# A change to a kernel

A Trainium2 kernel in Tile. Each change is traced through the code before it is run; then its result is given, and at the end why.

## The inputs

From the reference program:

~~~python
D_MODEL = 1024
BATCH = 1
SEQ = 512
DEPTH = 2
HEAD_DIM = 64
MIX_WIDTH = D_MODEL
FOURIER_WIDTH = MIX_WIDTH // 2
N_HEADS = (MIX_WIDTH - FOURIER_WIDTH) // HEAD_DIM
N_KV_HEADS = 2
KV_GROUP = N_HEADS // N_KV_HEADS
WINDOW = 128
BLOCK = 128
ROPE_THETA = 10000.0
D_FF = 2816
CONV_WIDTH = 3
EPS = 1e-6
Q_COLS = N_HEADS * HEAD_DIM
KV_COLS = N_KV_HEADS * HEAD_DIM
IN_COLS = FOURIER_WIDTH + Q_COLS + 2 * KV_COLS
kernel_name = "hybrid_fourier_swa_convffn_encoder"
_drawn_inputs = setup_inputs
def setup_inputs(seed: int = 0) -> dict:
    key = jax.random.key(seed)
    ks = jax.random.split(key, 16)
    f32 = jnp.float32
    res_scale = (2.0 * DEPTH) ** -0.5
    def nrm(k, shape, scale):
        return jax.random.normal(k, shape, f32) * scale
    return {
        "x": nrm(ks[0], (BATCH, SEQ, D_MODEL), 1.0),
        "norm1": 1.0 + nrm(ks[1], (DEPTH, D_MODEL), 0.02),
        "w_in": nrm(ks[2], (DEPTH, D_MODEL, IN_COLS), D_MODEL ** -0.5),
        "w_fourier": nrm(ks[3], (DEPTH, FOURIER_WIDTH, FOURIER_WIDTH), FOURIER_WIDTH ** -0.5),
        "b_fourier": nrm(ks[4], (DEPTH, FOURIER_WIDTH), 0.02),
        "q_norm": 1.0 + nrm(ks[5], (DEPTH, HEAD_DIM), 0.02),
        "k_norm": 1.0 + nrm(ks[6], (DEPTH, HEAD_DIM), 0.02),
        "sink": nrm(ks[7], (DEPTH, N_HEADS), 0.5),
        "g_fourier_out": 1.0 + nrm(ks[8], (DEPTH, FOURIER_WIDTH), 0.02),
        "g_attn_out": 1.0 + nrm(ks[9], (DEPTH, Q_COLS), 0.02),
        "w_o": nrm(ks[10], (DEPTH, MIX_WIDTH, D_MODEL), MIX_WIDTH ** -0.5 * res_scale),
        "norm2": 1.0 + nrm(ks[11], (DEPTH, D_MODEL), 0.02),
        "w_up": nrm(ks[12], (DEPTH, D_MODEL, 2 * D_FF), D_MODEL ** -0.5),
        "conv_w": nrm(ks[13], (DEPTH, CONV_WIDTH, 2 * D_FF), CONV_WIDTH ** -0.5),
        "conv_b": nrm(ks[14], (DEPTH, 2 * D_FF), 0.02),
        "w_down": nrm(ks[15], (DEPTH, D_FF, D_MODEL), D_FF ** -0.5 * res_scale),
    }
def setup_inputs(seed=0):
    import zlib
    import numpy as np
    out = dict(_drawn_inputs(seed))
    spreads = {}
    factors = {'norm1': 3.169,
     'b_fourier': 3.3,
     'q_norm': 6.724,
     'k_norm': 7.362,
     'sink': 8.0,
     'g_fourier_out': 6.714,
     'g_attn_out': 5.834,
     'norm2': 5.515,
     'conv_b': 5.217}
    for name, (base, spread) in spreads.items():
        noise = np.random.default_rng([zlib.crc32(name.encode()), seed]).standard_normal(out[name].shape)
        drawn = base * np.exp(spread * noise) if base else spread * noise
        out[name] = __import__('jax').numpy.asarray(drawn.astype(out[name].dtype))
    for name, factor in factors.items():
        out[name] = (out[name] * factor).astype(out[name].dtype)
    return out
~~~

## The kernel

This version passes the check below.

~~~python
import math
from contextlib import nullcontext
import concourse.bass as bass
import concourse.tile as tile
from concourse import mybir
from concourse.masks import make_identity
F32 = mybir.dt.float32
F32R = mybir.dt.float32r
I32 = mybir.dt.int32
AF = mybir.ActivationFunctionType
ALU = mybir.AluOpType
AX = mybir.AxisListType
PSUM = bass.MemoryType.PSUM
P = 128
D = 1024
S = 512
L = 2
HD = 64
NH = 8
NKV = 2
KT = D // P
NB = S // P
FW = 512
NF = FW // P
DFF = 2816
FT = DFF // P
EPS = 1e-6
NEG = -1.0e30
NWARM = 10
RATE, STEP0 = 1, 12
FFN_BANKS = ("mm", "mm", "mm", "av", "sc", "sc")
HALVES = [(0, 11), (11, 11)]
def encoder_kernel(tc, t):
    nc = tc.nc
    ctxs = []
    def pool(**kw):
        cm = tc.tile_pool(**kw)
        ctxs.append(cm)
        return cm.__enter__()
    cp = pool(name="const", bufs=1)
    wp = pool(name="weights", bufs=3)
    tp = pool(name="temps", bufs=2)
    sp = pool(name="small", bufs=2)
    ps = pool(name="psum", bufs=2, space=PSUM)
    dp = pool(name="scratch", bufs=1, space=bass.MemoryType.DRAM)
    uid = [0]
    nps = [0]
    def nm(s):
        uid[0] += 1
        return f"{s}_{uid[0]}"
    def f(x):
        return x.bitcast(F32)
    BANKS = {"mm": 3, "sc": 2, "tp": 2, "av": 1}
    TEMPS = {"act": (1024, 8), "m4": (1024, 5), "slab": (1024, 4), "pT": (2560, 2),
             "tA": (512, 5), "tF": (512, 6)}
    def psum(tag="mm"):
        return ps.tile([P, 512], F32, tag=tag, name=nm("ps"), bufs=BANKS[tag])
    def temp(n, tag, dt=F32):
        size, bufs = TEMPS[tag]
        return tp.tile([P, size], dt, tag=tag, name=nm(tag), bufs=bufs)[:, :n]
    def pair(tag, n=512):
        return temp(2 * n, tag, F32R).rearrange("p (s q) -> p s q", s=2)
    def act(out, in_, func=AF.Copy, **kw):
        return nc.scalar.activation(out, in_, func, **kw)
    def tt(out, a, b, op, eng=None):
        return (eng or nc.vector).tensor_tensor(out, a, b, op=op)
    def stt(out, a, s, b, op0, op1):
        return nc.vector.scalar_tensor_tensor(out=out, in0=a, scalar=s, in1=b, op0=op0, op1=op1)
    def split(hi, lo, src, scale=None, eng=None):
        if scale is None:
            act(hi, src)
            tt(lo, src, f(hi), ALU.subtract, eng)
        else:
            act(hi, src, scale=scale)
            stt(lo, src, scale, f(hi), ALU.mult, ALU.subtract)
    def mm3(out, a, b, start, stop, after=None, **kw):
        with tc.issue_after(after) if after is not None else nullcontext():
            nc.tensor.matmul(out, a[0], b[0], start=start, stop=False, **kw)
            nc.tensor.matmul(out, a[1], b[0], start=False, stop=False, **kw)
            nc.tensor.matmul(out, a[0], b[1], start=False, stop=stop, **kw)
    def wtile():
        return wp.tile([P, 1024], F32, tag="wraw", name=nm("wraw"))
    def wload(src, n):
        raw = wtile()
        nc.sync.dma_start(raw[:, :n], src)
        return raw[:, :n]
    def wsplit(raw, eng=None, hi_eng=None):
        hi = wp.tile([P, 512], F32R, tag="whi", name=nm("whi"), bufs=5)
        lo = wp.tile([P, 512], F32R, tag="wlo", name=nm("wlo"), bufs=5)
        n = raw.shape[-1]
        if hi_eng is None:
            act(hi[:, :n], raw)
        else:
            hi_eng.tensor_copy(hi[:, :n], raw)
        tt(lo[:, :n], raw, f(hi)[:, :n], ALU.subtract, eng)
        return hi, lo
    def wchunks(src, n, step=512, eng=None):
        raw = wload(src, n)
        return [wsplit(raw[:, c:min(c + step, n)], eng) for c in range(0, n, step)]
    kept = {}
    def presplit(l):
        late = []
        def keep(key, src):
            n = src.shape[-1]
            two = [temp(n, "tA", F32R) for _ in range(2)]
            split(two[0], two[1], src)
            kept[key] = [dp.tile([P, n], F32, tag=f"{key}{s}", name=nm("kept")) for s in range(2)]
            store()
            late.append(lambda: [nc.sync.dma_start(o, f(z)) for o, z in zip(kept[key], two)])
        def store():
            while late:
                late.pop()()
        def cols(src, n, step):
            def load():
                raw = temp(1024, "m4")
                nc.sync.dma_start(raw[:, :n], src)
                return [raw[:, c:c + step] for c in range(0, n, step)]
            return load
        def wu(kk):
            raw = load_wu(l, kk, temp(1024, "m4"))
            return [raw[:, :512], raw[:, 512:]]
        jobs = []
        for grp in (1, 0):
            for kk in range(KT // 2):
                jobs.append((cols(t["w_qkv"][l, grp, kk], 768, 384), [f"qkv{grp}{2 * kk + i}" for i in range(2)]))
        for kk in range(KT // 2):
            jobs.append((lambda kk=kk: wu(kk), [f"u{2 * kk + i}" for i in range(2)]))
        for j in range(NF):
            jobs.append((lambda j=j: [load_wf(l, j, temp(1024, "m4"))], [f"f{j}"]))
        for half in range(2):
            for mp in range(KT // 2):
                jobs.append((cols(t["w_o"][l, half, :, mp * 1024:(mp + 1) * 1024], 1024, 512),
                             [f"o{half}{2 * mp + i}" for i in range(2)]))
        got = jobs[0][0]()
        for n, (_, keys) in enumerate(jobs):
            for i, key in enumerate(keys):
                keep(key, fold_w(got[i]) if key[0] == "f" else got[i])
                if i == len(keys) - 1 and n + 1 < len(jobs):
                    got = jobs[n + 1][0]()
                yield
        store()
        while True:
            yield
    def fetch(key, n=512):
        w = [wp.tile([P, 512], F32R, tag=z, name=nm(z), bufs=5) for z in ("whi", "wlo")]
        for o, z in zip(w, kept[key]):
            nc.sync.dma_start(f(o)[:, :n], z)
        return w
    def rsqrt(ssq, n, inv, tag, bufs=2):
        v, r, q = [sp.tile([P, n], F32, tag=tag + z, name=nm(tag + z), bufs=bufs) for z in "vrq"]
        it = sp.tile([P, n], I32, tag=tag + "i", name=nm(tag + "i"), bufs=bufs)
        nc.vector.tensor_scalar(v, ssq, inv, EPS, op0=ALU.mult, op1=ALU.add)
        nc.vector.tensor_scalar(it, v.bitcast(I32), 1, None, op0=ALU.logical_shift_right)
        nc.vector.tensor_scalar(r.bitcast(I32), it, -1, float(0x5F3759DF), op0=ALU.mult, op1=ALU.add)
        for _ in range(3):
            tt(q, r, r, ALU.mult)
            stt(q, q, -0.5, v, ALU.mult, ALU.mult)
            stt(r, q, 1.5, r, ALU.add, ALU.mult)
        return r
    def col_rstd(acc, inv, tag="tp"):
        pt = psum(tag)
        for b in range(NB):
            nc.tensor.matmul(pt[:, 2 * b:2 * b + 2], acc[:, b * P:(b + 1) * P], ones2, start=True, stop=True)
        return rsqrt(pt[:, 0:2 * NB:2], NB, inv, "n")
    def row_rstd(r, tag="tp"):
        pt = psum(tag)
        for b in range(NB):
            nc.tensor.matmul(pt[:, b * P:(b + 1) * P], r[:, b:b + 1].to_broadcast([P, P]), ident, start=True, stop=True)
        rb = cp.tile([P, 512], F32, tag="rb", name=nm("rb"), bufs=2)
        act(rb, pt)
        return rb
    pa = cp.tile([P, 72], F32, tag="pa", name="pa")
    nc.sync.dma_start(pa, t["pa"])
    x = [cp.tile([P, 512], F32, tag=f"x{k}", name=f"x{k}") for k in range(KT)]
    first_w = []
    for k in range(KT):
        nc.sync.dma_start(x[k], t["xT"][k])
        if k % 2 == 0 and k < 6:
            first_w.append(wload(t["w_qkv"][0, 1, k // 2], 768))
    pb = cp.tile([P, 1248], F32, tag="pb", name="pb")
    nc.sync.dma_start(pb, t["pb"])
    pos = [0]
    def cut(src, *shape):
        n = math.prod(shape)
        v = src[:, pos[0]:pos[0] + n]
        pos[0] += n
        d = " ".join("abc"[:len(shape)])
        return v.rearrange(f"p ({d}) -> p {d}", **dict(zip("abc", shape)))
    g1, g2 = cut(pa, L, KT), cut(pa, L, KT)
    gF, gA, bF = cut(pa, L, NF), cut(pa, L, NF), cut(pa, L, NF)
    sink = cut(pa, L, NH)
    pos[0] = 0
    cw, cb = cut(pb, L, 3, 2 * FT), cut(pb, L, 2 * FT)
    qkg = cut(pb, L, 4, HD)
    mask = cut(pb, 3 * P)
    zero = temp(512, "tF")
    nc.vector.memset(zero, 0.0)
    warm = temp(512, "tF", F32R)
    act(warm, zero)
    wps = psum("sc")
    for _ in range(NWARM):
        nc.tensor.matmul(wps, warm[:, :P], warm, start=True, stop=True)
    ident = cp.tile([P, P], F32, tag="ident", name="ident")
    make_identity(nc, ident)
    ones2 = cp.tile([P, 2], F32, tag="ones2", name="ones2")
    nc.vector.memset(ones2, 1.0)
    nsink = cp.tile([P, L, NH], F32, tag="nsink", name="nsink")
    nc.vector.tensor_scalar(nsink, sink, -1.0, None, op0=ALU.mult)
    vz = [cp.tile([P, NB, 320], F32R, tag=f"vz{s}", name=f"vz{s}") for s in range(2)]
    for s in range(2):
        nc.gpsimd.memset(f(vz[s]), 0.0)
    tab = []
    altr = cp.tile([1, 258], F32R, tag="altr", name="altr")
    def load_tables():
        rows = t["dft"].rearrange("i p c -> (i p) c")[:, 257:]
        for i in range(2):
            raw = wtile()
            nc.sync.dma_start(raw[:, :257], t["dft"][i, :, :257])
            if i == 0:
                nc.gpsimd.memset(raw[:1, 257:512], 0.0)
                nc.sync.dma_start(raw[1:16, 257:512], rows[:15])
                nc.sync.dma_start(raw[16:, 257:512], rows[15:P - 1])
            else:
                nc.sync.dma_start(raw[:, 257:512], rows[P - 1:2 * P - 1])
            th = cp.tile([P, 512], F32R, tag=f"th{i}", name=f"th{i}")
            tl = cp.tile([P, 512], F32R, tag=f"tl{i}", name=f"tl{i}")
            split(th, tl, raw[:, :512])
            tab.append((th, tl))
        for i in range(2):
            two = []
            for s, z in enumerate(tab[i]):
                o = cp.tile([P, 512], F32R, tag=f"t{s}{i + 2}", name=f"t{s}{i + 2}")
                act(o[:, 0::2], f(z)[:, 0::2])
                act(o[:, 1::2], f(z)[:, 1::2], scale=-1.0)
                two.append(o)
            tab.append(two)
        alt = wtile()[:1, :258]
        nc.sync.dma_start(alt, t["alt"])
        act(altr, alt)
    def add_square(acc, src, first, tag="tF"):
        if first:
            act(acc, src, AF.Square)
        else:
            sq = temp(512, tag)
            act(sq, src, AF.Square)
            tt(acc, acc, sq, ALU.add)
    def norm_tile(k, g, acc):
        a = pair("act")
        split(a[:, 0, :], a[:, 1, :], x[k], scale=g[:, k:k + 1])
        add_square(acc, x[k], k == 0)
        return a
    def accum(tag="acc"):
        return cp.tile([P, 512], F32, tag=tag, name=nm(tag), bufs=1)
    def fold(dst, src, scale):
        up = temp(256, "tF")
        act(up[:, :255], src[:, 257:512], scale=scale)
        nc.vector.tensor_scalar(dst[:, 0:257:256], src[:, 0:257:256], scale, None, op0=ALU.mult)
        stt(dst[:, 1:256], src[:, 1:256], scale, up[:, 254::-1], ALU.mult, ALU.add)
        stt(dst[:, 257:512], src[:, 1:256], scale, up[:, 254::-1], ALU.mult, ALU.subtract)
    def load_wf(l, j, raw=None):
        raw = wtile() if raw is None else raw
        nc.sync.dma_start(raw[:, :512].rearrange("p (z c) -> p z c", z=2),
                          t["w_fold"][l, j].rearrange("p (z c) -> p z c", z=2)[:, :, :256])
        return raw
    def fold_w(raw):
        w = raw[:, 512:]
        tt(w[:, :256], raw[:, :256], raw[:, 256:512], ALU.add)
        tt(w[:, 256:], raw[:, :256], raw[:, 256:512], ALU.subtract)
        nc.vector.memset(w[:1, 256:384], 0.0)
        return w
    def load_wu(l, kk, raw=None):
        raw = wtile() if raw is None else raw
        nc.sync.dma_start(raw.rearrange("p (k c) -> p k c", k=2),
                          t["w_in"][l, 2 * kk * P:2 * (kk + 1) * P, 0:FW].rearrange("(k p) c -> p k c", p=P))
        return raw
    acc = accum()
    xg = [norm_tile(k, g1[:, 0, :], acc) for k in range(KT)]
    for l in range(L):
        r1 = col_rstd(acc, 1.0 / D)
        qraw = {}
        for grp in (1, 0):
            pq = [psum(("mm", "mm", "mm", "av")[b] if grp else ("sc", "sc", "tp", "tp")[b]) for b in range(NB)]
            for kk in range(KT // 2):
                if not l:
                    raw = first_w.pop(0) if first_w else wload(t["w_qkv"][l, grp, kk], 768)
                for k in (2 * kk, 2 * kk + 1):
                    if l:
                        w = fetch(f"qkv{grp}{k}", 384)
                    else:
                        w = wsplit(raw[:, (k % 2) * 384:(k % 2 + 1) * 384], hi_eng=nc.vector if grp == 1 else None)
                    for b in range(NB):
                        mm3(pq[b][:, :384], [xg[k][:, s, b * P:(b + 1) * P] for s in range(2)],
                            [w[s][:, :384] for s in range(2)], k == 0, k == KT - 1)
            z = temp(1536, "pT").rearrange("p (b c) -> p b c", b=NB)
            n = 256 if grp else 384
            for b in range(NB):
                act(z[:, b, :n], pq[b][:, :n], scale=r1[:, b:b + 1])
                if grp:
                    o = [vz[s][:, b, 64:320].rearrange("p (g d) -> p g d", g=2)[:, :, :64] for s in range(2)]
                    split(o[0], o[1], pq[b][:, 256:384].rearrange("p (g d) -> p g d", g=2), scale=r1[:, b:b + 1])
            for i in range(n // P):
                qraw[(3 if i == 0 else "k") if grp else i] = z[:, :, i * P:(i + 1) * P].rearrange("p b (h d) -> p b h d", h=2)
        if l == 0:
            load_tables()
        pu = [psum("mm" if b < 3 else "av") for b in range(NB)]
        for kk in range(KT // 2):
            raw = None if l else load_wu(l, kk)
            for k in (2 * kk, 2 * kk + 1):
                w = fetch(f"u{k}") if l else wsplit(raw[:, (k % 2) * 512:(k % 2 + 1) * 512])
                for b in range(NB):
                    mm3(pu[b], [xg[k][:, s, b * P:(b + 1) * P] for s in range(2)], w, k == 0, k == KT - 1)
        ub = []
        for b in range(NB):
            uf = temp(512, "tF")
            fold(uf, pu[b], r1[:, b:b + 1])
            a = pair("act")
            split(a[:, 0, :], a[:, 1, :], uf)
            ub.append(a)
        ra = sp.tile([P, 4, NB, HD], F32, tag="ropetab", name=nm("ropetab"), bufs=1)
        nc.sync.dma_start(ra, t["rope"])
        for i in range(4):
            tt(ra[:, i], ra[:, i], qkg[:, l, i, None, :].to_broadcast([P, NB, HD]), ALU.mult)
        ropeA, ropeB = (ra[:, 0], ra[:, 2]), (ra[:, 1], ra[:, 3])
        dims = dict(b=NB, h=2)
        shape = [P, NB, 2, HD]
        def prep(us):
            n = len(us)
            ssq = sp.tile([P, n, NB, 2], F32, tag=f"qkssq{n}", name=nm("qkssq"), bufs=1)
            t12 = []
            for i, u in enumerate(us):
                two = temp(1024, "slab").rearrange("p (z b h d) -> p z b h d", z=2, **dims)
                act(two[:, 1], qraw[u], AF.Square)
                nc.vector.tensor_reduce(out=ssq[:, i], in_=two[:, 1], axis=AX.X, op=ALU.add)
                t12.append(two)
            r = rsqrt(ssq.rearrange("p n b h -> p (n b h)"), n * NB * 2, 1.0 / HD, f"qk{n}", 1)
            r = r.rearrange("p (n b h) -> p n b h", n=n, h=2)
            out = []
            for i, u in enumerate(us):
                t1, t2 = t12[i][:, 0], t12[i][:, 1]
                isk = u == "k"
                tt(t1, qraw[u], r[:, i, :, :, None].to_broadcast(shape), ALU.mult)
                for z in range(2):
                    d0, d1 = z * 32, 32 - z * 32
                    tt(t2[:, :, :, d0:d0 + 32], t1[:, :, :, d1:d1 + 32],
                       ropeB[isk][:, :, None, d0:d0 + 32].to_broadcast([P, NB, 2, 32]), ALU.mult)
                tt(t1, t1, ropeA[isk][:, :, None, :].to_broadcast(shape), ALU.mult)
                tt(t1, t1, t2, ALU.add)
                if isk:
                    kss = []
                    for h in range(2):
                        ks = temp(1024, "m4", F32R).rearrange("p (b s c d) -> p b s c d", b=NB, s=2, c=2)
                        split(ks[:, :, 0], ks[:, :, 1], t1[:, :, h, None, :].to_broadcast([P, NB, 2, HD]))
                        kss.append(ks)
                    out.append(kss)
                    continue
                qs = temp(1024, "m4", F32R).rearrange("p (b h s d) -> p b h s d", s=2, **dims)
                split(qs[:, :, :, 0, :], qs[:, :, :, 1, :], t1)
                out.append(qs)
            return out
        def turn_q(qs, tag):
            o = pair(tag)
            for h in range(2):
                pt = psum("tp")
                for b in range(NB):
                    nc.tensor.transpose(pt[:, b * P:(b + 1) * P], f(qs[:, b, h].rearrange("p s d -> p (s d)")), ident)
                act(o[:, h, :], pt)
            return o
        def turn_k(kss):
            o = [pair("m4") for _ in range(NKV)]
            for h in range(2):
                for s in range(2):
                    pt = psum("tp")
                    for b in range(NB):
                        nc.tensor.transpose(pt[:, b * P:(b + 1) * P],
                                            f(kss[h][:, b, s].rearrange("p c d -> p (c d)")), ident)
                    act(o[h][:, s, :], pt)
            return o
        accA = accum()
        off = [0, 2, 5, 8]
        steps = []
        ya = {}
        def attention(p, first_pair):
            g = p // 2
            py = psum("av")
            first = True
            for e in range(2):
                h = 2 * p + e
                nmax, den = [sp.tile([P, NB], F32, tag=z, name=nm(z), bufs=3) for z in ("nmax", "den")]
                pT = temp(2560, "pT", F32R).rearrange("p (s b q) -> p s b q", s=2, q=P)
                for i in range(NB):
                    j0, j1 = max(0, i - 1), min(NB - 1, i + 1)
                    n = (j1 - j0 + 1) * P
                    m0 = P if i == 0 else 0
                    sc = psum("sc")
                    for s in range(2):
                        nc.tensor.matmul(sc[:, :n], qT[p][:, e, i * P:(i + 1) * P], kT[g][:, s, j0 * P:(j1 + 1) * P],
                                         start=s == 0, stop=s == 1)
                    pr = temp(385, "tA")
                    nc.gpsimd.tensor_copy(pr[:, n:n + 1], nsink[:, l, h:h + 1])
                    nc.vector.tensor_tensor_reduce(
                        out=pr[:, :n], in0=sc[:, :n], in1=mask[:, m0:m0 + n], scale=-1.0 / math.sqrt(HD),
                        scalar=nsink[:, l, h:h + 1], op0=ALU.add, op1=ALU.min, accum_out=nmax[:, i:i + 1])
                    act(pr[:, :n + 1], pr[:, :n + 1], AF.Exp, scale=-1.0, bias=nmax[:, i:i + 1], accum_out=den[:, i:i + 1])
                    nc.vector.reciprocal(den[:, i:i + 1], den[:, i:i + 1])
                    nc.gpsimd.tensor_scalar(pr[:, :n], pr[:, :n], den[:, i:i + 1], 1.0, op0=ALU.mult, op1=ALU.mult)
                    pp = psum("tp")
                    for j in range(n // P):
                        tr = nc.tensor.transpose(pp[:, j * P:(j + 1) * P], pr[:, j * P:(j + 1) * P], ident)
                    steps.append(tr.ins)
                    o = pT[:, :, off[i]:off[i] + n // P, :].rearrange("p s b q -> p s (b q)")
                    split(o[:, 0, :], o[:, 1, :], pp[:, :n])
                c0 = 128 * g + 64 * (1 - e)
                for j in range(NB):
                    i0, i1 = max(0, j - 1), min(NB - 1, j + 1)
                    st = off[i0] + j - max(0, i0 - 1)
                    rhs = [pT[:, s, st:st + 2 * (i1 - i0) + 1:2, :] for s in range(2)]
                    lhs = [vz[s][:, j, c0:c0 + P] for s in range(2)]
                    mm3(py[:, i0 * P:(i1 + 1) * P], lhs, rhs, first, e == 1 and j == NB - 1, skip_group_check=True)
                    first = False
            ya[p] = pair("act")
            split(ya[p][:, 0, :], ya[p][:, 1, :], py, scale=gA[:, l, p:p + 1])
            add_square(accA, py, first_pair)
        kss, qs3 = prep(("k", 3))
        kT = turn_k(kss)
        qT = {3: turn_q(qs3, "m4")}
        for p, qs in enumerate(prep((0, 1, 2))):
            qT[p] = turn_q(qs, "act")
        attention(3, True)
        for p in range(3):
            attention(p, False)
        def tail_out(pe, scale):
            b = tp.tile([1, 2, 258], F32R, tag="tail", name=nm("tail"), bufs=1)
            split(b[:, 0, :], b[:, 1, :], pe[2][:1, :258], scale=scale)
            return b
        def stage_out(pe, po, scale):
            tiles = []
            for m in range(2):
                a = pair("slab")
                split(a[:, 0, :257], a[:, 1, :257], pe[m][:, :257], scale=scale)
                split(a[:, 0, 257:], a[:, 1, 257:], po[:, m * 256 + 1:(m + 1) * 256], scale=scale)
                tiles.append(a)
            return tiles, tail_out(pe, scale)
        pe = [psum(), psum()]
        po = psum()
        pe.append(psum())
        for m, (c0, c1) in enumerate(((0, 128), (128, 256), (256, 257))):
            for b in range(NB):
                mm3(pe[m][:c1 - c0, :258], [ub[b][:, s, c0:c1] for s in range(2)], [z[:, 0:258] for z in tab[b]],
                    b == 0, b == NB - 1)
        for m in range(2):
            for b in range(NB):
                mm3(po[:, m * 256:(m + 1) * 256], [ub[b][:, s, 256 + m * P:384 + m * P] for s in range(2)],
                    [z[:, 256:512] for z in tab[b]], m == 0 and b == 0, b == NB - 1, skip_group_check=True)
        ue, ut = stage_out(pe, po, 1.0)
        pe = [psum(), psum()]
        po = psum()
        pe.append(psum())
        for m, (c0, c1) in enumerate(((0, 128), (128, 256), (256, 257))):
            o = pe[m][:c1 - c0, :258]
            for i in range(2):
                mm3(o, [z[:, c0:c1] for z in tab[i]], [ue[i][:, s, 0:258] for s in range(2)], i == 0, False)
            for s in range(2):
                nc.tensor.matmul(o, altr[:, c0:c1], ut[:, s, :], start=False, stop=s == 1)
        for m in range(2):
            for i in range(2):
                mm3(po[:, m * 256:(m + 1) * 256], [z[:, 256 + m * P:384 + m * P] for z in tab[i]],
                    [ue[i][:, s, 256:512] for s in range(2)], m == 0 and i == 0, i == 1, skip_group_check=True)
        ue, ut = stage_out(pe, po, 1.0 / 512.0)
        accF = accum("accF")
        yf = []
        for j in range(NF):
            pu = psum()
            pv = psum()
            c0, c1 = j * P, (j + 1) * P
            wtr = sp.tile([1, P], F32, tag="wtr", name=nm("wtr"), bufs=1)
            nc.sync.dma_start(wtr, t["w_fourier"][l, 256:257, c0:c1])
            wt = sp.tile([1, 2, P], F32R, tag="wt", name=nm("wt"), bufs=1)
            split(wt[:, 0, :], wt[:, 1, :], wtr)
            w = fetch(f"f{j}") if l else wsplit(fold_w(load_wf(l, j)))
            wsum = [[z[:, i * P:(i + 1) * P] for z in w] for i in range(4)]
            for i in range(2):
                mm3(pu[:, :258], wsum[i], [ue[i][:, s, 0:258] for s in range(2)], i == 0, False)
            mm3(pu[:, :258], [wt[:, s, :] for s in range(2)], [ut[:, s, :] for s in range(2)], False, True)
            for i in range(2):
                mm3(pv[:, :256], wsum[2 + i], [ue[i][:, s, 256:512] for s in range(2)], i == 0, i == 1)
            u = temp(258, "tF")
            act(u, pu[:, :258], AF.Identity, bias=bF[:, l, j:j + 1])
            y = temp(512, "tF")
            nc.vector.tensor_copy(y[:, 0:257:256], u[:, 0:257:256])
            tt(y[:, 1:256], u[:, 1:256], pv[:, 1:256], ALU.subtract)
            tt(y[:, 511:256:-1], u[:, 1:256], pv[:, 1:256], ALU.add)
            add_square(accF, y, j == 0)
            yf.append(y)
        rbF = row_rstd(col_rstd(accF, 1.0 / FW, "mm"), "mm")
        ys = []
        for j in range(NF):
            stt(yf[j], yf[j], gF[:, l, j:j + 1], rbF, ALU.mult, ALU.mult)
            a = pair("slab")
            split(a[:, 0, :], a[:, 1, :], yf[j])
            ys.append(a)
        nfill = [0]
        def proj(order, src, w, tag):
            o = psum(tag)
            for i, k in enumerate(order):
                after = None
                if src is ys:
                    after = steps[min(STEP0 + nfill[0] // RATE, 31)]
                    nfill[0] += 1
                mm3(o, [z[:, k * P:(k + 1) * P] for z in w], [src[k][:, s, :] for s in range(2)], i == 0, i == NF - 1, after)
            return o
        def wo(half, mp):
            if l:
                return [fetch(f"o{half}{2 * mp + i}") for i in range(2)]
            return wchunks(t["w_o"][l, half, :, mp * 1024:(mp + 1) * 1024], 1024)
        for mp in range(KT // 2):
            for i, w in enumerate(wo(0, mp)):
                m = 2 * mp + i
                tt(x[m], x[m], proj((0, 1, 2, 3), ys, w, "mm"), ALU.add)
        rbA = row_rstd(col_rstd(accA, 1.0 / FW))
        acc2 = accum()
        h2 = []
        for mp in range(KT // 2):
            for i, w in enumerate(wo(1, mp)):
                m = 2 * mp + i
                o = proj((3, 0, 1, 2), ya, w, ("mm", "mm", "mm", "av", "sc", "sc", "mm", "mm")[m])
                ts = temp(512, "tF")
                tt(ts, o, rbA, ALU.mult)
                tt(x[m], x[m], ts, ALU.add)
                h2.append(norm_tile(m, g2[:, l, :], acc2))
        rb2 = row_rstd(col_rstd(acc2, 1.0 / D))
        acc = accum()
        ahead = presplit(l + 1) if l < L - 1 else iter(lambda: 0, 1)
        for f0, nf in HALVES:
            gu = []
            for fi in range(f0, f0 + nf):
                ys_ = []
                n = fi - f0
                for z in range(2):
                    m = fi + z * FT
                    w = wchunks(t["w_up"][l, m], 1024)
                    nps[0] += 1
                    o = psum(FFN_BANKS[nps[0] % len(FFN_BANKS)])
                    for k in range(KT):
                        mm3(o, [q[:, (k % 4) * P:(k % 4 + 1) * P] for q in w[k // 4]], [h2[k][:, s, :] for s in range(2)],
                            k == 0, k == KT - 1)
                    u = temp(512, "tF")
                    tt(u, o, rb2, ALU.mult)
                    y = temp(512, "tF")
                    act(y, u, AF.Identity, scale=cw[:, l, 1, m:m + 1], bias=cb[:, l, m:m + 1])
                    stt(y[:, 1:], u[:, :-1], cw[:, l, 0, m:m + 1], y[:, 1:], ALU.mult, ALU.add)
                    stt(y[:, :-1], u[:, 1:], cw[:, l, 2, m:m + 1], y[:, :-1], ALU.mult, ALU.add)
                    ys_.append(y)
                    if (2 * n + z) % 3 == 2:
                        next(ahead)
                act(ys_[0], ys_[0], AF.Silu)
                tt(ys_[0], ys_[0], ys_[1], ALU.mult, nc.gpsimd if l else nc.vector)
                if n < 4:
                    a = pair("slab")
                elif n < 8:
                    if n % 2 == 0:
                        two = temp(2048, "pT", F32R).rearrange("p (n s q) -> p n s q", n=2, s=2)
                    a = two[:, n % 2]
                else:
                    a = pair("m4")
                split(a[:, 0, :], a[:, 1, :], ys_[0])
                gu.append(a)
            nxt = []
            for m in range(KT):
                next(ahead)
                next(ahead)
                w = []
                for c in range(0, nf, 8):
                    n = min(8, nf - c)
                    w += wchunks(t["w_down"][l, m, :, (f0 + c) * P:(f0 + c + n) * P], n * P)
                end = l == L - 1 and f0 + nf == FT
                nh = 2 if end and m == KT - 1 else 1
                for h in range(nh):
                    q0, q1 = h * S // nh, (h + 1) * S // nh
                    nps[0] += 1
                    o = psum(FFN_BANKS[nps[0] % len(FFN_BANKS)])[:, q0:q1]
                    for k in range(nf):
                        mm3(o, [z[:, (k % 4) * P:(k % 4 + 1) * P] for z in w[k // 4]],
                            [gu[k][:, s, q0:q1] for s in range(2)], k == 0, k == nf - 1)
                    tt(x[m][:, q0:q1], x[m][:, q0:q1], o, ALU.add)
                    if end:
                        nc.sync.dma_start(t["out"][m, :, q0:q1], x[m][:, q0:q1])
                if l < L - 1 and f0 + nf == FT:
                    nxt.append(norm_tile(m, g1[:, l + 1, :], acc))
            xg = nxt
    for cm in reversed(ctxs):
        cm.__exit__(None, None, None)
def _layout(inp):
    import numpy as np
    f32 = np.float32
    a = {k: np.asarray(v) for k, v in inp.items()}
    o = {}
    o["xT"] = a["x"][0].T.reshape(KT, P, S)
    def cols(v, n):
        return v.reshape(L, n, P).transpose(2, 0, 1)
    qn, kn = a["q_norm"], a["k_norm"]
    sw = lambda v: np.concatenate([v[:, HD // 2:], v[:, :HD // 2]], axis=1)
    inv_freq = 1.0 / (10000.0 ** (np.arange(0, HD, 2, dtype=f32) / f32(HD)))
    ang = np.arange(S, dtype=f32)[:, None] * inv_freq.astype(f32)[None, :]
    c, s = np.cos(ang), np.sin(ang)
    blk = lambda v: v.reshape(NB, P, HD).transpose(1, 0, 2)
    q, k = np.arange(P)[:, None], np.arange(P)[None, :]
    def pack(*vs):
        return np.concatenate([v.reshape(P, -1) for v in vs], axis=1)
    o["pa"] = pack(
        cols(a["norm1"], KT), cols(a["norm2"], KT), cols(a["g_fourier_out"], NF), cols(a["g_attn_out"], NF),
        cols(a["b_fourier"], NF), np.broadcast_to(a["sink"][None], (P, L, NH)))
    o["pb"] = pack(
        a["conv_w"].reshape(L, 3, 2 * FT, P).transpose(3, 0, 1, 2), cols(a["conv_b"], 2 * FT),
        np.broadcast_to(np.stack([qn, sw(qn), kn, sw(kn)], axis=1)[None], (P, L, 4, HD)),
        np.concatenate([np.where(k >= q, 0.0, NEG), np.zeros((P, P)), np.where(k <= q, 0.0, NEG)], axis=1))
    o["rope"] = np.stack([blk(np.concatenate(z, axis=1)) for z in ((c, c), (-s, s), (c, c), (-s, s))], axis=1)
    o["w_in"] = a["w_in"]
    o["w_fourier"] = a["w_fourier"]
    wf = a["w_fourier"]
    fold = np.zeros((L, 4, P, 2, FW), f32)
    for i in range(2):
        fold[:, i, :, 0] = wf[:, i * P:(i + 1) * P]
        r = FW - (i * P + np.arange(P))
        ok = r < FW
        fold[:, i, ok, 1] = wf[:, r[ok]]
        r = 1 + i * P + np.arange(P)
        ok = r < FW // 2
        fold[:, 2 + i, ok, 0] = wf[:, r[ok]]
        fold[:, 2 + i, ok, 1] = wf[:, FW - r[ok]]
    o["w_fold"] = fold.reshape(L, 4, P, 2, NF, P).transpose(0, 4, 2, 3, 1, 5).reshape(L, NF, P, 2 * FW)
    o["w_o"] = a["w_o"].reshape(L, 2, NF, P, KT, P).transpose(0, 1, 3, 4, 2, 5).reshape(L, 2, P, KT * NF * P)
    wq = a["w_in"][:, :, FW:].reshape(L, KT // 2, 2, P, 2, 384)
    o["w_qkv"] = wq.transpose(0, 4, 1, 3, 2, 5).reshape(L, 2, KT // 2, P, 768)
    o["w_up"] = a["w_up"].reshape(L, KT, P, 2 * FT, P).transpose(0, 3, 2, 1, 4).reshape(L, 2 * FT, P, KT * P)
    o["w_down"] = a["w_down"].reshape(L, FT, P, KT, P).transpose(0, 3, 2, 1, 4).reshape(L, KT, P, FT * P)
    dft = np.zeros((2, P, 512))
    r = np.arange(256)[:, None]
    dft[:, :, 0:257] = np.cos(2 * np.pi * ((r * np.arange(257)) % 512) / 512).reshape(2, P, 257)
    dft[:, :, 257:512] = np.sin(2 * np.pi * (((r + 1) * np.arange(1, 256)) % 512) / 512).reshape(2, P, 255)
    o["dft"] = dft
    o["alt"] = np.where(np.arange(258) % 2 == 0, 1.0, -1.0)[None]
    return {k: np.ascontiguousarray(v, dtype=f32) for k, v in o.items()}
def kernel(**inputs):
    import numpy as _np
    import concourse.bacc as _bacc
    from concourse.bass_utils import run_bass_kernel_spmd as _run
    nc = _bacc.Bacc("TRN2", target_bir_lowering=False, num_devices=1)
    arrays, t = {}, {}
    for name, a in _layout(inputs).items():
        arrays[f"in_{name}_dram"] = a
        t[name] = nc.dram_tensor(f"in_{name}_dram", a.shape, _mybir_dt(a), kind="ExternalInput").ap()
    t["out"] = nc.dram_tensor("out_0_dram", (KT, P, S), F32, kind="ExternalOutput").ap()
    with tile.TileContext(nc, schedule_with_timeline_sim=True) as tc:
        encoder_kernel(tc, t)
    r = _run(nc, [arrays], core_ids=[0])
    out = _np.asarray(r.results[0]["out_0_dram"])
    return _np.ascontiguousarray(out.reshape(D, S).T).reshape(1, S, D)
def _mybir_dt(a):
    return mybir.dt.from_np(a.dtype)
~~~

## The check

Each version is built for the chip and then run in the instruction-level simulator with its race detector on. The run must end, and the outputs must be finite and agree with the reference within bounds. A version can fail by a data race, a semaphore race, a deadlock, NaN or inf, wrong values, a read of memory that it has not written, or a refusal by the build. The simulator fills memory that was never written with NaN and refuses most reads of bytes that still belong to an earlier tile. Tile gives a tile its slot at its first write; tiles of one tag take their slots in the order in which the code first writes them, while other ready work may be reordered; a deadlock over slots is found when the kernel is built. The race detector takes semaphore waits and drains, with what follows from them, as order. Queue order serves between TensorE's matmuls and transposes, except in the row-tile case below; on another engine it does not order a compute instruction's write after an earlier compute instruction's read, whatever the distance. It also counts as data races, when nothing orders them, two engines on one PSUM bank and 32-partition quadrant, reads included; two matmuls from different row tiles of one tiling mode into one bank and quadrant; and two Pool instructions in which different Q7 cores both read or both write the same 16 partitions, the cores being counted from each operand's start partition. A wait on an engine's compute instruction covers its earlier compute instructions. Most reads of SBUF or PSUM bytes last written under another tensor's name are refused, padding included.

## Change 1, to the kernel above

~~~diff
--- before.py
+++ after.py
@@ -423,11 +423,6 @@
         kss, qs3 = prep(("k", 3))
         kT = turn_k(kss)
         qT = {3: turn_q(qs3, "m4")}
-        for p, qs in enumerate(prep((0, 1, 2))):
-            qT[p] = turn_q(qs, "act")
-        attention(3, True)
-        for p in range(3):
-            attention(p, False)
         def tail_out(pe, scale):
             b = tp.tile([1, 2, 258], F32R, tag="tail", name=nm("tail"), bufs=1)
             split(b[:, 0, :], b[:, 1, :], pe[2][:1, :258], scale=scale)
@@ -440,9 +435,8 @@
                 split(a[:, 0, 257:], a[:, 1, 257:], po[:, m * 256 + 1:(m + 1) * 256], scale=scale)
                 tiles.append(a)
             return tiles, tail_out(pe, scale)
-        pe = [psum(), psum()]
+        pe = [psum(), psum(), psum("sc")]
         po = psum()
-        pe.append(psum())
         for m, (c0, c1) in enumerate(((0, 128), (128, 256), (256, 257))):
             for b in range(NB):
                 mm3(pe[m][:c1 - c0, :258], [ub[b][:, s, c0:c1] for s in range(2)], [z[:, 0:258] for z in tab[b]],
@@ -452,9 +446,11 @@
                 mm3(po[:, m * 256:(m + 1) * 256], [ub[b][:, s, 256 + m * P:384 + m * P] for s in range(2)],
                     [z[:, 256:512] for z in tab[b]], m == 0 and b == 0, b == NB - 1, skip_group_check=True)
         ue, ut = stage_out(pe, po, 1.0)
-        pe = [psum(), psum()]
+        for p, qs in enumerate(prep((0, 1, 2))):
+            qT[p] = turn_q(qs, "act")
+        attention(3, True)
+        pe = [psum(), psum(), psum("sc")]
         po = psum()
-        pe.append(psum())
         for m, (c0, c1) in enumerate(((0, 128), (128, 256), (256, 257))):
             o = pe[m][:c1 - c0, :258]
             for i in range(2):
@@ -466,6 +462,7 @@
                 mm3(po[:, m * 256:(m + 1) * 256], [z[:, 256 + m * P:384 + m * P] for z in tab[i]],
                     [ue[i][:, s, 256:512] for s in range(2)], m == 0 and i == 0, i == 1, skip_group_check=True)
         ue, ut = stage_out(pe, po, 1.0 / 512.0)
+        attention(0, False)
         accF = accum("accF")
         yf = []
         for j in range(NF):
@@ -498,6 +495,8 @@
             a = pair("slab")
             split(a[:, 0, :], a[:, 1, :], yf[j])
             ys.append(a)
+        for p in (1, 2):
+            attention(p, False)
         nfill = [0]
         def proj(order, src, w, tag):
             o = psum(tag)
~~~

### Trace

1. The hunks in order:
- Hunk 1 removes `prep((0, 1, 2))`, three `turn_q(qs, "act")` and all four attentions from before the Fourier stages. This touches, among others, tags slab, m4, act, tp, sc, tA, tF, pT and av.
- Hunk 2 allocates stage 1's `pe` as `[psum(), psum(), psum("sc")]`. The one-row output moves from mm to sc.
- Hunk 3 puts `prep((0, 1, 2))`, the three `turn_q` calls and `attention(3, True)` after the first `stage_out`. Stage 2's `pe[2]` also takes sc.
- Hunk 4 puts `attention(0, False)` after the second `stage_out`.
- Hunk 5 puts attentions 1 and 2 after the `ys` loop, before `proj`.

2. Hunk 2, PSUM. BANKS gives mm 3, sc 2, tp 2, av 1, which is 8 banks. Stage 1 uses three mm (`pe[0]`, `pe[1]`, `po`) and one sc. The output `pe[2][:1, :258]` is 1032 bytes, inside a bank. `tail_out` reads only row 0, `[:1, :258]`, which the matmul writes. The sc slots last held the `grp` 0 projection, released by the `act(z...)` evacuation. Stage 1 closes.

3. Hunk 3, slab, which has `"slab": (1024, 4)`. First writes now come in this order:
- `k` and `3` from the first prep, released once their rope and split are done;
- `ue` m=0 and m=1 from `stage_out(pe, po, 1.0)`;
- `two` for u=0, 1 and 2 from the second prep.

The two `ue` tiles are still read by stage 2. Two slots remain for three prep tiles.

4. Can u=0 or u=1 give its slot back before u=2 is written? The first loop of prep writes all three `ssq[:, i]`. Then one `rsqrt(ssq.rearrange("p n b h -> p (n b h)"), ...)` covers n=3. Every `tt(t1, qraw[u], r[...])` needs that `r`, and the last reader of `two` is the split after it. `ssq[:, 2]` comes from `act(two[:, 1], qraw[2], AF.Square)`, the blocked first write. Neither slot can return, so u=2 must wait for a stage-1 `ue` tile.

5. Can stage 2 run ahead of prep and free `ue`? Its operands are `tab`, `ue`, `ut` and `altr`, none of them from prep. Its mm banks come free after the first `stage_out`. But its m=2 trip writes `pe[2]`, tag sc, and reads both tiles through `[ue[i][:, s, 0:258] for s in range(2)]`. Both tiles stay live until that sc tile is written. In sc order it stands behind the eight `sc = psum("sc")` of `attention(3, True)`.

6. Can those eight go through without prep? Operands `qT[3]` and `kT[1]` exist already. Each sc tile is released by `tensor_tensor_reduce`, which writes `pr = temp(385, "tA")`, with 5 slots. A `pr` is released only after its transposes into `pp = psum("tp")`. In tp order `pp` follows the six `pt = psum("tp")` of the three `turn_q` calls. The first of those transposes reads `qs` of u=0, which needs `r`, blocked in step 4.

7. By hand: score trips 1 to 5 take the five tA slots and free their sc banks. Trips 6 and 7 write the two sc banks, but the first write of `pr` number 6, `nc.gpsimd.tensor_copy(pr[:, n:n + 1], ...)`, has no slot. Trip 8 has no sc bank, and `pe[2]` comes after it. The cycle is: slab u=2, `ue` release, stage 2 `pe[2]`, eight sc tiles, tA slots, `pp`, `turn_q`, `r`, slab u=2.

8. Might another tag's reordering open it? A second link joins the same knot. The pT tag has 2 slots, held by the two `z` tiles, and `z` of grp 0 is `qraw[0..2]`, read by the blocked prep. Head e=1 of attention(3) would wait there too. In the earlier order prep's three slabs were released before `ue` was first written, so 4 slots were enough.

9. Remaining places. act: four `ub` are released by stage 1, then three `qT` and four `ya` fit in 8. Second `stage_out`: two old and two new slabs are 4. tail has one slot; the second `tail_out` follows the last `altr` matmul reading the first `ut`, so it closes. `steps` still gets 32 entries, in order 3, 0, 1, 2, before `proj` indexes at most 31. `accA` is complete before `col_rstd(accA...)`. m4: `kT` 2 and `qT[3]` 1 leave two for three `qs`; `turn_q` of the first returns one, were `r` available.

10. Weighing: the arithmetic and order of sums are unchanged, and no unordered access turned up. The slab knot occurs in layer 0 on every schedule that keeps each tag's first-write order, and no reordering across tags opens it. The forecast is a slot deadlock found at the build.

Verdict before the run: it deadlocks (chance of passing: 4 in 100).

### Result

The version deadlocked.

~~~text
DeadlockException: Deadlock detected!
Tile tA_185_1042 (needed by I-1043, InstTensorCopy from kernel.py::399) is waiting for a slot of tag 'tA' of pool 'temps' (bufs=5); all of that tag's slots are held by tA_167_955, tA_170_969, tA_173_984, tA_176_999, tA_182_1028.
Tile ropetab_1254_5893 (needed by I-5894, InstDMACopy from kernel.py::320) is waiting for a slot of tag 'ropetab' of pool 'small' (bufs=1); all of that tag's slots are held by ropetab_114_694.
Tile wtr_256_1386 (needed by I-1387, InstDMACopy from kernel.py::473) is waiting for a slot of tag 'wtr' of pool 'small' (bufs=1); all of that tag's slots are held by wtr_246_1346.
Tile wt_247_1348 (needed by I-1349, InstActivation from kernel.py::64) is waiting for a slot of tag 'wt' of pool 'small' (bufs=1); all of that tag's slots are held by wt_238_1310.
Tile wraw_372_1928 (needed by I-1929, InstDMACopy from kernel.py::85) is waiting for a slot of tag 'wraw' of pool 'weights' (bufs=3); all of that tag's slots are held by wraw_351_1814, wraw_358_1852, wraw_365_1890.
Tile whi_354_1820 (needed by I-1822, InstActivation from kernel.py::64) is waiting for a slot of tag 'whi' of pool 'weights' (bufs=5); all of that tag's slots are held by whi_240_1318, whi_249_1356, whi_259_1396, whi_269_1436, whi_352_1816.
Tile slab_145_866 (needed by I-867, InstActivation from kernel.py::64) is waiting for a slot of tag 'slab' of pool 'temps' (bufs=4); all of that tag's slots are held by slab_139_846, slab_140_851, slab_143_860, slab_144_863.
Tile ps_190_1069 (needed by I-1070, InstMatmult from kernel.py::396) is waiting for a slot of tag 'sc' of pool 'psum' (bufs=2); all of that tag's slots are held by ps_184_1039, ps_187_1054.
If the tiles on a line above must be live at the same time, raise bufs= for their tag or give some of them another tag.
  line 652, in kernel: with tile.TileContext(nc, schedule_with_timeline_sim=True) as tc:
~~~

## Trying a fix

Steps 3 to 7 found this knot. slab_145_866 is u=2; slab_143_860 and slab_144_863 are u=0 and 1, behind slab_139_846 and slab_140_851, both `ue`. tA_185_1042 and ps_190_1069 are its score trips 6 and 8. The repair moves only `prep((0, 1, 2))` and its `turn_q` loop before stage 1.

~~~diff
--- before.py
+++ after.py
@@ -424,4 +424,6 @@
         kT = turn_k(kss)
         qT = {3: turn_q(qs3, "m4")}
+        for p, qs in enumerate(prep((0, 1, 2))):
+            qT[p] = turn_q(qs, "act")
         def tail_out(pe, scale):
             b = tp.tile([1, 2, 258], F32R, tag="tail", name=nm("tail"), bufs=1)
@@ -447,6 +449,4 @@
                     [z[:, 256:512] for z in tab[b]], m == 0 and b == 0, b == NB - 1, skip_group_check=True)
         ue, ut = stage_out(pe, po, 1.0)
-        for p, qs in enumerate(prep((0, 1, 2))):
-            qT[p] = turn_q(qs, "act")
         attention(3, True)
         pe = [psum(), psum(), psum("sc")]
~~~

The three prep slabs precede `ue` in slab order, so all three fit without it, and both `z` tiles in pT can be released. The four attentions stay interleaved. In act, four `ub`, three `qT` and `ya[3]` fill 8 slots; `ya[0]` can take a slot that stage 1 releases. The sc order then closes, tF peaks at 6, and 32 `steps` precede `proj`. A second hidden slot cycle is the remaining risk, judged small. Chance of passing: 92 in 100.

The patched version passed the check.

The pass confirms that moving the prep block back before stage 1 removes the slot cycle; the patched version was not run on a chip. The patch cures the fault by reordering first writes. It gives up the part of hunk 3 that put query preparation and its `turn_q` calls behind the first `stage_out`; all four attentions stay where the change put them. A fifth slab slot is another place to mend, with its space uncounted.

## Why change 1 failed

The deciding rule is the check's: tiles of one tag are first written in code order, and each needs a free slot. Reordering other ready work cannot bring stage 2's sc tile ahead of the score tiles that precede it in the code. Before the change, the second prep stood before `stage_out`, so its three slabs could be released without any reader of `ue`.

On a chip. The build stops while the instructions are being ordered, so no program exists and nothing reaches a chip.

The trace in hindsight. The forecast of the trace was right, and steps 3 to 7 decided it.

Step 8 is false in "held by the two `z` tiles": the grp 1 `z` holds `qraw[3]` and `qraw["k"]`, whose last readers are in the first prep, so its slot comes free. Only the grp 0 `z` is kept by the blocked prep. "Head e=1 of attention(3) would wait there too" fails on that ground as well: head 0 can take the free slot, and its own `mm3` calls release it again once the transposes run. The pT tag was thus no second cause to mend. Step 8 also says that in the earlier order the three slabs of prep "were released before `ue` was first written"; the slots do not force that, since three prep slabs and the first `ue` tile fit in 4. Only the second `ue` tile has to wait for a prep slab, and prep can give one back without any reader of `ue`.

To carry over. When a block that writes several tiles of one tag before a shared reduction is moved between the producer and consumer of other tiles of that tag, add both sets against `bufs`, and follow the consumer's own tags to see whether it can run first.
